# A change to a kernel

A Trainium2 kernel in Tile. Each change is traced through the code before it is run; then its result is given, and at the end why.

## The inputs

From the reference program:

~~~python
D_MODEL = 1024
BATCH = 1
SEQ = 512
DEPTH = 2
N_META = 16
S5_GROUP = 16
S5_GROUPS = D_MODEL // S5_GROUP
S5_STATE = 64
N_HEADS = 16
HEAD_DIM = D_MODEL // N_HEADS
D_FF = ((8 * D_MODEL + 3 * 256 - 1) // (3 * 256)) * 256
Q_BLOCK = 128
N_A_LAYERS = DEPTH // 2
N_B_LAYERS = DEPTH - N_A_LAYERS
RMS_EPS = 1e-6
DT_MIN = 1e-3
DT_MAX = 1e-1
kernel_name = "s5_yoco_stickbreaking_hybrid"
_drawn_inputs = setup_inputs
def setup_inputs(seed: int = 0) -> dict:
    key = jax.random.key(seed)
    ks = jax.random.split(key, 24)
    f32 = jnp.float32
    G, P, C = S5_GROUPS, S5_STATE, S5_GROUP
    HD = N_HEADS * HEAD_DIM
    x = jax.random.normal(ks[0], (BATCH, SEQ, D_MODEL), f32)
    meta_tokens = jax.random.normal(ks[1], (N_META, D_MODEL), f32)
    norm_mix = 1.0 + 0.02 * jax.random.normal(ks[2], (DEPTH, D_MODEL), f32)
    norm_ffn = 1.0 + 0.02 * jax.random.normal(ks[3], (DEPTH, D_MODEL), f32)
    n_idx = jnp.arange(P, dtype=f32)
    s5_a_re = -0.5 + 0.01 * jax.random.normal(ks[4], (N_A_LAYERS, G, P), f32)
    s5_a_im = math.pi * n_idx + 0.01 * jax.random.normal(ks[5], (N_A_LAYERS, G, P), f32)
    s5_log_dt = jax.random.uniform(ks[6], (N_A_LAYERS, G), f32, math.log(DT_MIN), math.log(DT_MAX))
    s5_b_re = jax.random.normal(ks[7], (N_A_LAYERS, G, P, C), f32) * (2 * C) ** -0.5
    s5_b_im = jax.random.normal(ks[8], (N_A_LAYERS, G, P, C), f32) * (2 * C) ** -0.5
    s5_c_re = jax.random.normal(ks[9], (N_A_LAYERS, G, C, P), f32) * P ** -0.5
    s5_c_im = jax.random.normal(ks[10], (N_A_LAYERS, G, C, P), f32) * P ** -0.5
    s5_d = jax.random.normal(ks[11], (N_A_LAYERS, D_MODEL), f32)
    s5_w_glu = jax.random.normal(ks[12], (N_A_LAYERS, D_MODEL, 2 * D_MODEL), f32) * D_MODEL ** -0.5
    norm_kv = 1.0 + 0.02 * jax.random.normal(ks[13], (D_MODEL,), f32)
    w_kv = jax.random.normal(ks[14], (D_MODEL, 2 * HD), f32) * D_MODEL ** -0.5
    w_q = jax.random.normal(ks[15], (N_B_LAYERS, D_MODEL, HD), f32) * D_MODEL ** -0.5
    w_o = jax.random.normal(ks[16], (N_B_LAYERS, HD, D_MODEL), f32) * HD ** -0.5
    w_ffn_in = jax.random.normal(ks[17], (DEPTH, D_MODEL, 2 * D_FF), f32) * D_MODEL ** -0.5
    w_ffn_out = jax.random.normal(ks[18], (DEPTH, D_FF, D_MODEL), f32) * D_FF ** -0.5
    norm_final = 1.0 + 0.02 * jax.random.normal(ks[19], (D_MODEL,), f32)
    return {"x": x, "meta_tokens": meta_tokens, "norm_mix": norm_mix, "norm_ffn": norm_ffn,
            "s5_a_re": s5_a_re, "s5_a_im": s5_a_im, "s5_log_dt": s5_log_dt,
            "s5_b_re": s5_b_re, "s5_b_im": s5_b_im, "s5_c_re": s5_c_re, "s5_c_im": s5_c_im,
            "s5_d": s5_d, "s5_w_glu": s5_w_glu, "norm_kv": norm_kv, "w_kv": w_kv,
            "w_q": w_q, "w_o": w_o, "w_ffn_in": w_ffn_in, "w_ffn_out": w_ffn_out,
            "norm_final": norm_final}
def setup_inputs(seed=0):
    import zlib
    import numpy as np
    out = dict(_drawn_inputs(seed))
    spreads = {}
    factors = {'norm_mix': 5.137,
     'norm_ffn': 2.989,
     's5_a_re': 8.0,
     'norm_kv': 4.878,
     'norm_final': 2.846}
    for name, (base, spread) in spreads.items():
        noise = np.random.default_rng([zlib.crc32(name.encode()), seed]).standard_normal(out[name].shape)
        drawn = base * np.exp(spread * noise) if base else spread * noise
        out[name] = __import__('jax').numpy.asarray(drawn.astype(out[name].dtype))
    for name, factor in factors.items():
        out[name] = (out[name] * factor).astype(out[name].dtype)
    return out
~~~

## The kernel

This version passes the check below. Parts that the changes do not touch are left out, as marked.

~~~python
import math
from contextlib import ExitStack
import numpy as np
import concourse.bass as bass
import concourse.tile as tile
from concourse import mybir
from concourse._compat import with_exitstack
F32 = mybir.dt.float32
F32R = mybir.dt.float32r
BF16 = mybir.dt.bfloat16
I32 = mybir.dt.int32
ACTF = mybir.ActivationFunctionType
ALU = mybir.AluOpType
PSUM = bass.MemoryType.PSUM
DRAM = bass.MemoryType.DRAM
D = 1024
KD = D // 128
NTOK = 528
NREAL = 512
T = 8
NCH = NTOK // T
NG = 64
NPAIR = NG // 2
NST = 64
CH = 16
NH = 16
AHEAD = 2
SQB = 6
PADW = (T - 1) * CH
GLU1 = (2, 2, 2, 3, 3, 3, 4, 4, 5, 5, 5, 6, 7)
FILLS = {3: (3, 3), 4: (5, 4), 5: (4, 4), 6: (5, 5), 7: (2, 3), 8: (2, 4), 9: (2, 5)}
N1F = len(GLU1)
PAIRS = (6, 0, 4, 1, 3, 2, 5, 7)
HD = 64
DFF = 2816
KF = DFF // 128
EPS = 1e-6
MAGIC = 12582912.0
G_MIX0, G_FFN0, G_KV, G_MIX1, G_FFN1, G_FIN, G_D = range(7)
OFF = {0: 0, 1: 128, 2: 256, 3: 384}
@with_exitstack
def trunk_kernel(ctx, tc, xu, xn, prm, octp, gvec, c_id, c_rev, c_i16, c_blk, c_mask,
# ... lines 43 to 45 left out
    base = ctx.enter_context(tc.tile_pool(name="base", bufs=1))
    raw_p = ctx.enter_context(tc.tile_pool(name="wraw", bufs=3))
    wh_p = ctx.enter_context(tc.tile_pool(name="wh", bufs=3))
    wl_p = ctx.enter_context(tc.tile_pool(name="wl", bufs=3))
    rs_p = ctx.enter_context(tc.tile_pool(name="rs", bufs=1))
    x_p = ctx.enter_context(tc.tile_pool(name="xs", bufs=1))
    dram = ctx.enter_context(tc.tile_pool(name="dram", bufs=1, space=DRAM))
    h = [base.tile([128, NTOK], F32, tag=f"h{k}", name=f"h{k}") for k in range(KD)]
    gv = base.tile([128, 7, KD], F32, tag="gv", name="gv")
    ident = base.tile([128, 128], F32, tag="ident", name="ident")
    ones = base.tile([128, 128], F32, tag="ones", name="ones")
    epsc = base.tile([128, 1], F32, tag="epsc", name="epsc")
    steps = []
    def add_w(src, n, kt):
        for f in range(n):
            k0 = 0
            while k0 < kt:
                nk = min(8, kt - k0)
                steps.append((src, f, k0, nk))
                k0 += nk
# ... lines 66 to 80 left out
    def w_load(n):
        while state["load"] <= min(n, len(steps) - 1):
            i = state["load"]
            src, f, k0, nk = steps[i]
            r = raw_p.tile([128, 8, 128], F32, tag="raw", name=f"raw{i}")
            sp.dma_start(out=r[:, 0:nk, :], in_=src[f, :, k0 * 128:(k0 + nk) * 128].rearrange("p (k m) -> p k m", m=128))
            raws[i] = r
            state["load"] += 1
    def w_split(n):
        while state["split"] <= min(n, len(steps) - 1):
# ... lines 91 to 96 left out
            else:
                wh = wh_p.tile([128, 8, 128], F32R, tag="wh", name=f"wh{i}")
                wl = wl_p.tile([128, 8, 128], F32R, tag="wl", name=f"wl{i}")
# ... lines 100 to 103 left out
    def w_next(ahead=AHEAD):
        i = state["use"]
        w_split(i + ahead)
        state["use"] += 1
        return splits.pop(i), steps[i][3], steps[i][2]
    def mm_steps(ps, xh, xl, cols, first=True, last=True, split_at=0, by_bank=False):
        (wh, wl), nk, k0 = w_next(AHEAD if split_at == 0 else AHEAD - 1)
        for k in range(nk):
# ... lines 112 to 121 left out
            yield
    def mm_tile(ps, xh, xl, cols, first=True, last=True):
        for _ in mm_steps([ps[:, 0], ps[:, 1]], xh, xl, cols, first, last):
            pass
    COLS_A = [(0, 0, 264), (1, 264, 264)]
    def x_tiles(n, lo=0, hi=KD, pre="x"):
        a = [x_p.tile([128, n], F32R, tag=f"{pre}h{k}", name=f"xh{k}") for k in range(lo, hi)]
        b = [x_p.tile([128, n], F32R, tag=f"{pre}l{k}", name=f"xl{k}") for k in range(lo, hi)]
        return a, b
    def split_x(k, xh, xl, n, gain):
        if gain is None:
            act.activation(out=xh[k], in_=h[k][:, 0:n], func=ACTF.Copy)
            dve.tensor_tensor(out=xl[k], in0=h[k][:, 0:n], in1=xh[k], op=ALU.subtract)
        else:
            g = gv[:, gain, k:k + 1]
            act.activation(out=xh[k], in_=h[k][:, 0:n], func=ACTF.Copy, scale=g)
            dve.scalar_tensor_tensor(out=xl[k], in0=h[k][:, 0:n], scalar=g, in1=xh[k], op0=ALU.mult, op1=ALU.subtract)
    def ssq_add(k, ssq, n, first):
        e = pool
        if first:
            e.tensor_tensor(out=ssq, in0=h[k][:, 0:n], in1=h[k][:, 0:n], op=ALU.mult)
        else:
            sq = rs_p.tile([128, NTOK], F32, tag="sq", name="sq")
            e.tensor_tensor(out=sq[:, 0:n], in0=h[k][:, 0:n], in1=h[k][:, 0:n], op=ALU.mult)
            e.tensor_tensor(out=ssq, in0=ssq, in1=sq[:, 0:n], op=ALU.add)
    def new_ssq(n):
        t = rs_p.tile([128, NTOK], F32, tag="ssq", name="ssq")
        return t[:, 0:n]
    def make_rstd(ps, ssq, n, tmp, mid=None):
        m = n // 2
        r = rs_p.tile([128, NTOK], F32, tag="rstd", name="rstd")
# ... lines 153 to 172 left out
    with ExitStack() as s5x:
        s5 = s5x.enter_context(tc.tile_pool(name="s5", bufs=1))
        psum = s5x.enter_context(tc.tile_pool(name="psA", bufs=3, space=PSUM))
        pstg = s5x.enter_context(tc.tile_pool(name="psS", bufs=1, space=PSUM))
        def bank2(name):
            return psum.tile([128, 2, 512], F32, tag="b2", name=name)
        def bank1(name):
            return pstg.tile([128, 512], F32, tag=name, name=name)
        ct = s5.tile([128, NPAIR, NCH], F32, tag="ct", name="ct")
        st = s5.tile([128, NPAIR, NCH], F32, tag="st", name="st")
        pr = s5.tile([128, 2, T + 1, NPAIR], F32, tag="pr", name="pr")
        y1 = s5.tile([128, T + 1, NPAIR, 2], F32, tag="y1", name="y1")
        y2 = s5.tile([128, T + 1, NPAIR, 2], F32, tag="y2", name="y2")
        m8 = s5.tile([128, NPAIR], F32, tag="m8", name="m8")
        rsu = s5.tile([128, NCH], F32, tag="rsu", name="rsu")
        dg = s5.tile([128, KD, CH], F32, tag="dg", name="dg")
        i16 = s5.tile([128, CH], F32, tag="i16", name="i16")
        phx = s5.tile([128, NCH, 24], I32, tag="parts", name="phx")
        phc = [s5.tile([128, NCH, 8], I32, tag="part3", name="phc0")] + [phx[:, :, 8 * j:8 * j + 8] for j in range(3)]
        pha = s5.tile([128, NCH, 8], F32, tag="part4", name="pha")
        hpi = s5.tile([128, 1], F32, tag="hpi", name="hpi")
        rev = s5.tile([NCH, NCH], F32, tag="rev", name="rev")
        io1 = s5x.enter_context(tc.tile_pool(name="io1", bufs=1))
        io2 = s5x.enter_context(tc.tile_pool(name="io2", bufs=2))
        io3 = s5x.enter_context(tc.tile_pool(name="io3", bufs=3))
        dect = [io1.tile([128, 4, NCH], F32, tag=f"dec{j}", name=f"dec{j}") for j in range(2)]
        for j in range(2):
            pool.memset(dect[j][:, :, 0:1], 0.0)
        opd, uu, ett_, oo, stg, vps, ysbs, es, es_b = {}, {}, {}, {}, {}, {}, {}, {}, {}
        def loads(o):
            p = io3.tile([128, 704], F32, tag="op", name="op")
            sp.dma_start(out=p, in_=octp[o])
            opd[o], uu[o] = p, h[o].rearrange("p (g c) -> p g c", g=8)
        def pb(o, comp):
            return pr[:, comp, 1:T, 4 * o:4 * o + 4].rearrange("p s a -> p a s").unsqueeze(3).to_broadcast([128, 4, T - 1, CH])
        def sc_stage(o):
            sc_ = bank1("sc")
            act.activation(out=sc_[:, 0:256], in_=opd[o][:, 192:448], func=ACTF.Copy)
            stg[o] = sc_
        def e_stage(o):
            p = opd[o]
            sb_ = bank1("sb")
            b_ = sb_[:, 0:128].rearrange("p (e q c) -> p e q c", e=2, q=4)
            dve.tensor_tensor(out=b_, in0=p[:, 0:128].rearrange("p (e q c) -> p e q c", e=2, q=4),
                              in1=p[:, 128:192].rearrange("p (q c) -> p q c", q=4).unsqueeze(1).to_broadcast([128, 2, 4, CH]), op=ALU.mult)
            et = io1.tile([128, 2, 4, T, CH], F32, tag="e", name="e")
            es[o], es_b[o] = et, b_
            n = T - 1
            def vb(e):
                return b_[:, e].unsqueeze(2).to_broadcast([128, 4, n, CH])
            ta = io1.tile([128, 4, n, CH], F32, tag="ta", name="ta")
            tb = io1.tile([128, 4, n, CH], F32, tag="tb", name="tb")
            dve.tensor_tensor(out=et[:, 0, :, 1:], in0=vb(0), in1=pb(o, 0), op=ALU.mult)
            yield
            dve.tensor_tensor(out=ta, in0=vb(1), in1=pb(o, 1), op=ALU.mult)
            pool.tensor_tensor(out=et[:, 0, :, 1:], in0=et[:, 0, :, 1:], in1=ta, op=ALU.subtract)
            yield
            dve.tensor_tensor(out=et[:, 1, :, 1:], in0=vb(0), in1=pb(o, 1), op=ALU.mult)
            yield
            dve.tensor_tensor(out=tb, in0=vb(1), in1=pb(o, 0), op=ALU.mult)
            pool.tensor_tensor(out=et[:, 1, :, 1:], in0=et[:, 1, :, 1:], in1=tb, op=ALU.add)
            yield
        def e_fin(o):
            b_ = es_b.pop(o)
            act.activation(out=es[o][:, :, :, 0, :], in_=b_, func=ACTF.Copy)
        def e_trans(o):
            et = es.pop(o)
            ep = bank2("ep")
            for e in range(2):
                for q in range(4):
                    pe.transpose(ep[:, e, 128 * q:128 * q + 128], et[:, e, q].rearrange("p s c -> p (s c)"), ident)
            ett = io1.tile([128, 2, 4, 128], F32, tag="et", name="et")
            for e in range(2):
                act.activation(out=ett[:, e], in_=ep[:, e].rearrange("p (q m) -> p q m", q=4), func=ACTF.Copy)
            ett_[o] = ett
        def v_mm(o):
            ett, u = ett_.pop(o), uu[o]
            vp = bank2("vp")
            for e in range(2):
                for g in range(8):
                    q, g2 = divmod(g, 2)
                    pe.matmul(vp[64 * g2:64 * g2 + 64, e, q * NCH:(q + 1) * NCH], lhsT=ett[:, e, q, 64 * g2:64 * g2 + 64],
                              rhs=u[:, g, :], start=True, stop=True)
            vps[o] = vp
        def u_stage(o):
            pool.tensor_tensor(out=uu[o], in0=uu[o], in1=rsu.unsqueeze(1).to_broadcast([128, 8, NCH]), op=ALU.mult)
        def dec_stage(o):
            act.activation(out=dect[o % 2][:, :, 1:], in_=m8[:, 4 * o:4 * o + 4].unsqueeze(2).to_broadcast([128, 4, NCH - 1]), func=ACTF.Copy)
        def drain(g):
            for _ in g:
                pass
        def weave(*gens):
            gens = list(gens)
            while gens:
                gens = [g for g in gens if next(g, 0) is None]
        with tc.tile_pool(name="init", bufs=1) as ini:
            def sm(tag, shape=(128, NPAIR), dt=F32):
                return ini.tile(list(shape), dt, tag=tag, name=tag)
# ... lines 271 to 283 left out
            def square(j):
                sq = ini.tile([128, 8, NCH], F32, tag=f"sq{j}", name="sq")
                act.activation(out=sq, in_=h[j].rearrange("p (g c) -> p g c", g=8), func=ACTF.Square)
                sqs.append(sq)
            def fold(j):
                for b in range(2):
                    pe.matmul(rps[:, b, 0:4 * NCH], lhsT=blk, rhs=sqs[j][:, 4 * b:4 * b + 4, :].rearrange("p g c -> p (g c)"),
                              start=(j == 0), stop=(j == KD - 1))
# ... lines 292 to 329 left out
            def ang_chain():
                dve.tensor_scalar(out=kq, in0=ang, scalar1=0.15915494309189535, scalar2=MAGIC, op0=ALU.mult, op1=ALU.add)
                yield
                dve.tensor_scalar(out=kq, in0=kq, scalar1=MAGIC, scalar2=None, op0=ALU.subtract)
                yield
                for c in (-6.28125, -0.0019350051879882812, -3.0199159819e-07):
                    dve.scalar_tensor_tensor(out=ang, in0=kq, scalar=c, in1=ang, op0=ALU.mult, op1=ALU.add)
                    yield
                dve.tensor_scalar(out=ang, in0=ang, scalar1=4294967296.0 / (2 * math.pi), scalar2=2147483520.0, op0=ALU.mult, op1=ALU.min)
                yield
                dve.tensor_scalar(out=ph[:, 1, :], in0=ang, scalar1=-2147483520.0, scalar2=None, op0=ALU.max)
                yield
# ... lines 342 to 345 left out
            def sincos():
                act.activation(out=sn, in_=ph, func=ACTF.Sin, scale=sc)
                act.activation(out=cs, in_=ph, func=ACTF.Abs)
                act.activation(out=cs, in_=cs, func=ACTF.Sin, scale=-sc, bias=hpi)
            def int_powers(p, cnt):
                w = p.shape[2]
                n = 2
                while n < cnt:
                    m = min(n, cnt - n)
                    pool.tensor_tensor(out=p[:, n, :], in0=p[:, n // 2, :], in1=p[:, n // 2, :], op=ALU.add)
                    if m > 1:
                        pool.tensor_tensor(out=p[:, n + 1:n + m, :], in0=p[:, 1:m, :],
                                           in1=p[:, n:n + 1, :].to_broadcast([128, m - 1, w]), op=ALU.add)
                    n += m
# ... lines 360 to 390 left out
            dec_stage(0)
            def tables(j):
                a = slice(8 * j, 8 * j + 8)
                act.activation(out=pha, in_=phc[j], func=ACTF.Abs)
                act.activation(out=ct[:, a], in_=pha.rearrange("p c a -> p a c"), func=ACTF.Sin, scale=-sc, bias=hpi)
                act.activation(out=st[:, a], in_=phc[j].rearrange("p c a -> p a c"), func=ACTF.Sin, scale=sc)
# ... lines 397 to 417 left out
            def f_chain():
                dve.tensor_scalar(out=am1, in0=pr[:, 0, 1, :], scalar1=1.0, scalar2=None, op0=ALU.subtract)
                a_i = pr[:, 1, 1, :]
                yield
                dve.tensor_tensor(out=fr, in0=am1, in1=are, op=ALU.mult)
                dve.tensor_tensor(out=t0, in0=a_i, in1=aim, op=ALU.mult)
                yield
                dve.tensor_tensor(out=fr, in0=fr, in1=t0, op=ALU.add)
                dve.tensor_tensor(out=fi, in0=a_i, in1=are, op=ALU.mult)
                yield
                dve.tensor_tensor(out=fr, in0=fr, in1=den, op=ALU.mult)
                dve.tensor_tensor(out=t0, in0=am1, in1=aim, op=ALU.mult)
                yield
                dve.tensor_tensor(out=fi, in0=fi, in1=t0, op=ALU.subtract)
                yield
                dve.tensor_tensor(out=fi, in0=fi, in1=den, op=ALU.mult)
                yield
            def fb(x):
                return x.unsqueeze(1).to_broadcast([128, T + 1, NPAIR])
            def q_chain():
                yield from f_chain()
                dve.tensor_tensor(out=qr, in0=pr[:, 0], in1=fb(fr), op=ALU.mult)
                yield
                dve.tensor_tensor(out=qt, in0=pr[:, 1], in1=fb(fi), op=ALU.mult)
                dve.tensor_tensor(out=qi, in0=pr[:, 0], in1=fb(fi), op=ALU.mult)
                yield
                dve.tensor_tensor(out=qr, in0=qr, in1=qt, op=ALU.subtract)
                dve.tensor_tensor(out=qt, in0=pr[:, 1], in1=fb(fr), op=ALU.mult)
                yield
                dve.tensor_tensor(out=qi, in0=qi, in1=qt, op=ALU.add)
            qr, qi, qt = (s5.tile([128, T + 1, NPAIR], F32, tag=("part5", "part6", "part4")[j], name=f"q{j}") for j in range(3))
            sc_stage(0)
            def e_rs():
                yield from e_stage(0)
                pool.tensor_copy(phx[:, 1, :], ph[:, T, 8:NPAIR])
                int_powers(phx, NCH)
                e_fin(0)
                yield from rs_chain()
# ... lines 456 to 460 left out
            for c0, c1 in ((0, 4), (4, NPAIR)):
                if c0:
                    tables(0)
                for g2 in range(2):
                    a = slice(64 * g2, 64 * g2 + 64)
                    act.activation(out=y1[0:64, :, c0:c1, g2], in_=qr[a, :, c0:c1], func=ACTF.Copy)
                    act.activation(out=y1[64:128, :, c0:c1, g2], in_=qi[a, :, c0:c1], func=ACTF.Copy, scale=-1.0)
                    act.activation(out=y2[0:64, :, c0:c1, g2], in_=qi[a, :, c0:c1], func=ACTF.Copy, scale=-1.0)
                    act.activation(out=y2[64:128, :, c0:c1, g2], in_=qr[a, :, c0:c1], func=ACTF.Copy, scale=-1.0)
            pool.tensor_tensor(out=dg, in0=i16.unsqueeze(1).to_broadcast([128, KD, CH]), in1=gv[:, G_D, :].unsqueeze(2).to_broadcast([128, KD, CH]), op=ALU.mult)
        oc = s5x.enter_context(tc.tile_pool(name="oct", bufs=1))
        oc2 = s5x.enter_context(tc.tile_pool(name="oct2", bufs=2))
        oc3 = s5x.enter_context(tc.tile_pool(name="oct3", bufs=3))
        mtile = [oc.tile([128, 8, 128], F32, tag=f"m{i}", name=f"m{i}") for i in range(2)]
        stile = [oc.tile([128, 4, 2, NCH + 1], F32, tag=f"s{i}", name=f"s{i}") for i in range(2)]
        zpad = oc.tile([128, PADW], F32, tag="zpad", name="zpad")
        pool.memset(zpad, 0.0)
        rdt = [dram.tile([CH, 8, PADW + T * CH], F32, tag=f"rd{i}", name=f"rd{i}") for i in range(2)]
        for i in range(2):
            sp.dma_start(out=rdt[i][:, :, 0:PADW].rearrange("c g k -> g c k"), in_=zpad)
            pool.memset(stile[i][:, :, :, 0:1], 0.0)
        zh, zl = x_tiles(NTOK)
        def o_stage(o):
            c_ = stg.pop(o)
            n = T + 1
            def xb(i):
                return c_[:, 128 * i:128 + 128 * i].rearrange("p (g c) -> p g c", g=8).unsqueeze(2).to_broadcast([128, 8, n, CH])
            def yb(y):
                return y[:, :, 4 * o:4 * o + 4, :].rearrange("p s q e -> p (q e) s").unsqueeze(3).to_broadcast([128, 8, n, CH])
            ot = oc3.tile([128, 8, n, CH], F32, tag="ot", name="ot")
            to = oc.tile([128, 8, n, CH], F32, tag="to", name="to")
            dve.tensor_tensor(out=ot, in0=xb(0), in1=yb(y1), op=ALU.mult)
            dve.tensor_tensor(out=to, in0=xb(1), in1=yb(y2), op=ALU.mult)
            pool.tensor_tensor(out=ot, in0=ot, in1=to, op=ALU.add)
            oo[o] = ot
        def r_mm(o):
            ot, p = oo[o], opd.pop(o)
            bb = p[:, 448:704].rearrange("p (g c) -> p g c", g=8)
            rp = bank2("rp")[:, 0]
            for q in range(4):
                for g2 in range(2):
                    pe.matmul(rp[32 * q:32 * q + 32, 0:128], lhsT=bb[:, 2 * q + g2, :],
                              rhs=ot[:, 2 * q + g2, 0:T, :].rearrange("p s c -> p (s c)"), start=(g2 == 0), stop=False)
                pe.matmul(rp[32 * q:32 * q + 32, 0:CH], lhsT=ident[:, 32 * q:32 * q + 32], rhs=dg[:, o, :], start=False, stop=True)
            rsb = oc.tile([128, T * CH], F32, tag="rsb", name="rsb")
            act.activation(out=rsb, in_=rp[:, 0:128], func=ACTF.Copy, scale=gv[:, G_MIX0, o:o + 1])
            return rsb
        def m_dma(o, rsb):
            rd = rdt[o % 2]
            sp.dma_start(out=rd[:, :, PADW:].rearrange("c g k -> g c k"), in_=rsb)
            src = bass.AP(rd.tensor, rd.offset, [[CH, T], [8 * (PADW + T * CH), CH], [PADW + T * CH, 8], [1, T * CH]])
            sp.dma_start(out=mtile[o % 2], in_=src)
        def rot(o):
# ... lines 514 to 518 left out
            def t4(tag):
                return oc.tile([128, 2, 4, NCH], F32, tag=tag, name=tag)
# ... lines 521 to 528 left out
            for e in range(2):
                dve.tensor_tensor_scan(out=w[:, e].rearrange("p a c -> p (a c)"), data0=dec.rearrange("p a c -> p (a c)"),
                                       data1=t1[:, e].rearrange("p a c -> p (a c)"), initial=0.0, op0=ALU.mult, op1=ALU.add)
            yield
            t1, t2 = t4("t1"), t4("t2")
            dve.tensor_tensor(out=t1, in0=w, in1=cb, op=ALU.mult)
            dve.tensor_tensor(out=t2, in0=w, in1=sb, op=ALU.mult)
            yield
            s = stile[o % 2]
            for g2 in range(2):
                a = slice(64 * g2, 64 * g2 + 64)
                dve.tensor_tensor(out=s[0:64, :, g2, 1:], in0=t1[a, 0], in1=t2[a, 1], op=ALU.subtract)
                dve.tensor_tensor(out=s[64:128, :, g2, 1:], in0=t1[a, 1], in1=t2[a, 0], op=ALU.add)
        def y_mm(o):
            u, ot, m, s = uu.pop(o), oo.pop(o), mtile[o % 2], stile[o % 2]
            yp = bank2("yp")
            ysb = oc.tile([NCH, T, 8, CH], F32, tag="ysb", name="ysb")
            for b in range(2):
                for g in range(4 * b, 4 * b + 4):
                    q, g2 = divmod(g, 2)
                    yo = yp[0:NCH, b, 128 * (g % 4):128 * (g % 4) + 128]
                    pe.matmul(yo, lhsT=u[:, g, :], rhs=m[:, g, :], start=True, stop=False)
                    pe.matmul(yo, lhsT=s[:, q, g2, 0:NCH], rhs=ot[:, g, 1:, :].rearrange("p s c -> p (s c)"), start=False, stop=True)
            for b in range(2):
                act.activation(out=ysb.rearrange("p t (b g) c -> p b g t c", b=2)[:, b], in_=yp[0:NCH, b].rearrange("p (g t c) -> p g t c", g=4, t=T), func=ACTF.Copy)
            ysbs[o] = ysb
        def z_out(o):
            ysb = ysbs.pop(o)
            zp = bank2("zp")
            for t in range(T - 1, -1, -1):
                s_ = T - 1 - t
                pe.transpose(zp[:, s_ // 4, (s_ % 4) * NCH:(s_ % 4 + 1) * NCH], ysb[:, t].rearrange("p g c -> p (g c)"), rev)
            zf = oc2.tile([128, NCH, T], F32, tag="zf", name="zf")
            for b in range(2):
                act.activation(out=zf.rearrange("p a s -> p s a")[:, 4 * b:4 * b + 4], in_=zp[:, b, 0:4 * NCH].rearrange("p (s a) -> p s a", s=4), func=ACTF.Gelu_apprx_tanh)
            zff = zf.rearrange("p a s -> p (a s)")
            act.activation(out=zh[o], in_=zff, func=ACTF.Copy)
            zfs[o] = zff
        def z_low(o):
            dve.tensor_tensor(out=zl[o], in0=zfs.pop(o), in1=zh[o], op=ALU.subtract)
        part, big = [], []
        zfs = {}
        def glu1():
            prev = None
            def evac():
                j = len(part)
                if j in (0, 2):
                    t = rs_p.tile([128, 2, 264], F32, tag=("sq", "rstd")[j // 2], name="part")
                elif j < 6:
                    t = x_p.tile([128, 2, 264], F32, tag={1: "sh0", 3: "sl0", 4: "sh1", 5: "sl1"}[j], name="part")
                elif j < 9:
                    if j == 6:
                        big.append(s5.tile([128, 3, 2, 264], F32, tag="parts", name="parts"))
                    t = big[0][:, j - 6]
                else:
                    t = s5.tile([128, 2, 264], F32, tag=f"part{j - 6}", name="part")
# ... lines 585 to 597 left out
        def fill(n):
            for _ in range(n):
                next(g1, None)
# ... lines 601 to 655 left out
        for j_, f in enumerate(PAIRS):
            sg = oc.tile([128, 2, 264], F32, tag=("t1", "t2", "w")[f % 3], name="sg")
# ... lines 658 to 691 left out
    def ffn(xh, xl, n, cols, ssq, gain_out, ssq_out, xo, extra=None, tail=None):
        m = n // 2
        with ExitStack() as fx:
            hp_ = fx.enter_context(tc.tile_pool(name="hid", bufs=1))
            ft = fx.enter_context(tc.tile_pool(name="ft", bufs=2))
            psum = [fx.enter_context(tc.tile_pool(name=f"psF{j}", bufs=2, space=PSUM)) for j in range(2)]
            def bank2(name, j):
                return psum[j].tile([128, 2, 512], F32, tag="b2", name=name)
            hh = [hp_.tile([128, n], F32R, tag=f"hh{k}", name=f"hh{k}") for k in range(KF)]
            hl = [hp_.tile([128, n], F32R, tag=f"hl{k}", name=f"hl{k}") for k in range(KF)]
            rstd = None
            for f in range(KF):
# ... lines 704 to 724 left out
                if rstd is None:
                    rp = bank2("rp", 1)
                    rstd = make_rstd([rp[:, 0], rp[:, 1]], ssq, n, [ft.tile([128, n], F32, tag=x, name=x) for x in ("g", "s")])
                rv = shp(rstd[:, 0:n])
                g_ = ft.tile([128, n], F32, tag="g", name="g")
                s_ = ft.tile([128, n], F32, tag="s", name="s")
# ... lines 731 to 761 left out
    with ExitStack() as ax:
        ac = ax.enter_context(tc.tile_pool(name="ac", bufs=1))
        qk = ax.enter_context(tc.tile_pool(name="qk", bufs=2))
        pj = ax.enter_context(tc.tile_pool(name="pj", bufs=3, space=PSUM))
        pz = ax.enter_context(tc.tile_pool(name="pz", bufs=2, space=PSUM))
        pw = ax.enter_context(tc.tile_pool(name="pw", bufs=2, space=PSUM))
        pp = ax.enter_context(tc.tile_pool(name="pp", bufs=1, space=PSUM))
        def bank(pool_, tag):
            return pool_.tile([128, 512], F32, tag=tag, name=tag)
        keep = ac.tile([128, 128], F32, tag="keep", name="keep")
        hide = rs_p.tile([128, NTOK], F32, tag="sq", name="hide")
# ... lines 773 to 775 left out
        qlz = [[ac.tile([128, NREAL], F32R, tag=f"qlz{e}{j}", name="qlz") for e in range(2)] for j in range(2)]
        vm = [ac.tile([128, 2, 128], F32R, tag=f"vm{j}", name="vm") for j in range(2)]
        wm = ac.tile([128, 512], F32R, tag="wm", name="wm")
# ... lines 779 to 783 left out
        for j in range(1, 4):
            th, tl = (ac.tile([128, 2, NREAL], F32R, tag=f"{t}{j}", name=f"{t}{j}") for t in ("xqh", "xql"))
            xqh += [th[:, k] for k in range(2)]
            xql += [tl[:, k] for k in range(2)]
        of = [ac.tile([128, NREAL], F32, tag=f"of{k}", name=f"of{k}") for k in range(KD)]
# ... lines 789 to 791 left out
        def scaled(ps, src_ps):
            dve.tensor_tensor(out=ps[:, 0:264], in0=src_ps[0][:, 0:264], in1=rb[0][:, 0:264], op=ALU.mult)
            dve.tensor_tensor(out=ps[:, 264:528], in0=src_ps[1][:, 0:264], in1=rb[0][:, 264:528], op=ALU.mult)
        def hold(it):
            next(it)
            for _ in it:
                yield
        def split_q(lo, hi):
            for k in range(lo, hi):
                split_x(k, xqh, xql, NREAL, G_MIX1)
        def proj_k(hp):
            ps = [bank(pj, "pj"), bank(pj, "pj")]
            it = hold(mm_steps(ps, kvh, kvl, COLS_A, split_at=5, by_bank=hp > 0))
            if not rb:
# ... lines 806 to 810 left out
                rb.append(make_rstd(rp, ssq2, NTOK, [ac.tile([128, NTOK], F32, tag=x, name=x) for x in ("kf", "ob")], lambda: split_q(6, KD)))
                act.preload_act_table_set("sigmoid_and_others")
            yield from it
            kf = ac.tile([128, NTOK], F32, tag="kf", name="kf")
            scaled(kf, ps)
            def piece(hh_):
                t = qk.tile([128, NTOK], F32R, tag=f"k{hh_}", name=f"k{hh_}")
                a, b = 64 * hh_, 64 - 64 * hh_
                act.activation(out=t[a:a + 64], in_=kf[a:a + 64], func=ACTF.Copy)
                dve.tensor_tensor(out=t[b:b + 64], in0=kf[a:a + 64], in1=t[a:a + 64], op=ALU.subtract)
                khl[2 * hp + hh_] = t
# ... lines 822 to 824 left out
        def proj_q(hp):
            ps = bank(pj, "pj")
            yield from hold(mm_steps([ps], xqh, xql, [(0, 0, NREAL)], split_at=1))
            qf = ac.tile([128, NTOK], F32, tag="kf", name="qf")[:, 0:NREAL]
            dve.scalar_tensor_tensor(out=qf, in0=ps, scalar=0.125, in1=rb[0][:, 0:NREAL], op0=ALU.mult, op1=ALU.mult)
            def piece(hh_):
                th = qk.tile([128, NREAL], F32R, tag=f"qh{hh_}", name=f"qh{hh_}")
                a, b = 64 * hh_, 64 - 64 * hh_
                act.activation(out=th[a:a + 64], in_=qf[a:a + 64], func=ACTF.Copy)
                act.activation(out=th[b:b + 64], in_=qf[a:a + 64], func=ACTF.Copy)
                tl = qlz[hp % 2][hh_]
                dve.tensor_tensor(out=tl[a:a + 64], in0=qf[a:a + 64], in1=th[a:a + 64], op=ALU.subtract)
                qhh[2 * hp + hh_], ql[2 * hp + hh_] = th, tl
# ... lines 838 to 840 left out
        def proj_v(hp):
# ... lines 842 to 850 left out
            vf = ac.tile([128, NTOK], F32, tag="kf" if hp else "ob", name="vf")
            scaled(vf, ps)
            def piece():
# ... lines 854 to 857 left out
                t = qk.tile([128, 4, 2, 128], F32R, tag="v", name="vhl")
# ... lines 859 to 871 left out
        BLOCKS = {0: [(0, 0, 0, 512, True)], 1: [(0, 1, 128, 400, True), (400, 0, 512, 16, False)],
                  2: [(0, 3, 384, 144, True), (144, 2, 256, 272, True)]}
        UN = (512, 416, 416)
        def att_z(hd, i):
# ... lines 876 to 882 left out
            be = qk.tile([128, n], F32, tag=f"be{i}", name=f"be{i}")
            ga = ac.tile([128, n], F32, tag=f"ga{i}", name=f"ga{i}")
            act.activation(out=ga, in_=z[:, 0:n], func=ACTF.Sigmoid, scale=-1.0)
            act.activation(out=be, in_=z[:, 0:n], func=ACTF.Sigmoid)
            def scan(c0, c1, init):
                m0 = 128 if c0 == 400 else 0
                dve.tensor_tensor_scan(out=ga[:, c0:c1], data0=ga[:, c0:c1], data1=hide[:, m0:m0 + c1 - c0], initial=init, op0=ALU.mult, op1=ALU.max)
# ... lines 890 to 907 left out
        def att_t(hd, gi):
            ca, cb, cc_ = (units[hd, i] for i in range(3))
            def src(kt, b):
                n = 128 if kt < 4 else 16
                if b == 0:
                    return ca[:, 128 * kt:128 * kt + n] if kt < 4 else cb[:, 400:416]
                if b == 1:
                    return cb[:, 128 * (kt - 1):128 * (kt - 1) + n]
                if b == 2:
                    return cc_[:, 144 + 128 * (kt - 2):144 + 128 * (kt - 2) + n]
                return cc_[:, 128 * (kt - 3):128 * (kt - 3) + n]
# ... lines 919 to 934 left out
            th = ac.tile([128, off], F32R, tag=f"wh{gi}", name="wth")
            tl = ac.tile([128, off], F32R, tag=f"wl{gi}", name="wtl")
# ... lines 937 to 939 left out
        def att_pv(hd):
            hp, hh_ = divmod(hd, 2)
            ps = bank(pp, "pv")
            t, m = vhl[hp]
            seq = [(kt, i) for kt in (3, 2, 1, 0, 4) for i in range(1 if kt == 4 else 2)]
            for j, (kt, i) in enumerate(seq):
                gi, off, n = wts[hd, kt]
                pe.matmul(ps[:, 0:n], lhsT=m[:, hh_, :] if kt == 4 else t[:, kt, hh_, :], rhs=wts[hd, "t", gi][i][:, off:off + n],
                          start=(j == 0), stop=(j == len(seq) - 1))
            ob = ac.tile([128, NTOK], F32, tag="ob", name="ob")[0:64, 0:NREAL]
            act.activation(out=ob, in_=ps[64:128], func=ACTF.Copy)
            dve.tensor_tensor(out=of[hp][64 * hh_:64 * hh_ + 64], in0=ps[0:64], in1=ob, op=ALU.add)
        def micro(w):
            ev = {}
            def put(hd, zs, ts, pv):
                for i, s_ in enumerate(zs):
                    ev.setdefault(s_, []).append(lambda i=i: att_z(hd, i))
                for g, s_ in enumerate(ts):
                    ev.setdefault(s_, []).append(lambda g=g: att_t(hd, g))
                if pv is not None:
                    ev.setdefault(pv, []).append(lambda: att_pv(hd))
# ... lines 961 to 973 left out
        def osplit(k):
            oh[k] = x_p.tile([128, NREAL], F32R, tag=f"xh{k}", name=f"oh{k}")
            ol[k] = x_p.tile([128, NREAL], F32R, tag=f"xl{k}", name=f"ol{k}")
            act.activation(out=oh[k], in_=of[k], func=ACTF.Copy)
            dve.tensor_tensor(out=ol[k], in0=of[k], in1=oh[k], op=ALU.subtract)
        def o_mm(wd, ps, k):
            wh, wl = wd[0]
            for j, (w, x) in enumerate(((wh, oh), (wh, ol), (wl, oh))):
                pe.matmul(ps, lhsT=w[:, k, :], rhs=x[k], start=(k == 0 and j == 0), stop=(k == KD - 1 and j == 2))
        def o_pre():
            def spare(j):
                return lambda: [ac.tile([128, 8, 128], F32R, tag=f"{t}{j}", name=t) for t in ("xqh", "xql")]
# ... lines 986 to 1001 left out
        def all_steps():
            for hp in range(KD):
                yield from proj_k(hp)
                if hp == 0:
                    yield from proj_v(hp)
                yield from proj_q(hp)
                if hp:
                    yield from proj_v(hp)
            yield from o_pre()
# ... lines 1011 to 1048 left out
    HN = NREAL // 2
    def tail(bank2, hh, hl):
        d = KD - 1
        fo = [x_p.tile([128, NREAL], F32, tag=f"xh{k}", name=f"fo{k}") for k in range(KD)]
# ... lines 1053 to 1055 left out
        sq7 = x_p.tile([128, NREAL], F32, tag="xl0", name="sq7")
        sml = x_p.tile([128, 16], F32, tag="xl2", name="sml")
        def cs(c):
            return slice(c * HN, c * HN + HN)
        def half(c, hooks):
            ps = banks[c][:, 0, 0:HN]
            for i, ((wh, wl), k, kk) in enumerate(seq):
                for fn in hooks.get(i, ()):
                    fn()
                for j, (w, x) in enumerate(((wh, hh), (wh, hl), (wl, hh))):
                    pe.matmul(ps, lhsT=w[:, k, :], rhs=x[kk][:, cs(c)], start=(i == 0 and j == 0), stop=(i == KF - 1 and j == 2))
        def add_sq(c):
            dve.tensor_tensor(out=h[d][:, cs(c)], in0=h[d][:, cs(c)], in1=banks[c][:, 0, 0:HN], op=ALU.add)
            act.activation(out=sq7[:, cs(c)], in_=h[d][:, cs(c)], func=ACTF.Square)
        def sums(c):
            rp = bank2("rp", c)
            for j in range(2):
                for q, t in enumerate((ssq4, sq7)):
                    pe.matmul(rp[:, 0, j:j + 1], lhsT=t[:, c * HN + 128 * j:c * HN + 128 * j + 128], rhs=ones[:, 0:1], start=(q == 0), stop=(q == 1))
            return rp
        def chain(c, rp):
            vv, tt, rr = (sml[:, 6 * c + 2 * j:6 * c + 2 * j + 2] for j in range(3))
            dve.tensor_scalar(out=vv, in0=rp[:, 0, 0:2], scalar1=1.0 / D, scalar2=EPS, op0=ALU.mult, op1=ALU.add)
            dve.tensor_scalar(out=tt.bitcast(I32), in0=vv.bitcast(I32), scalar1=1, scalar2=None, op0=ALU.logical_shift_right)
            dve.tensor_scalar(out=rr.bitcast(I32), in0=tt.bitcast(I32), scalar1=-1.0, scalar2=float(0x5F3759DF), op0=ALU.mult, op1=ALU.add)
            for _ in range(3):
                dve.tensor_tensor(out=tt, in0=rr, in1=rr, op=ALU.mult)
                dve.scalar_tensor_tensor(out=tt, in0=tt, scalar=-0.5, in1=vv, op0=ALU.mult, op1=ALU.mult)
                dve.scalar_tensor_tensor(out=rr, in0=tt, scalar=1.5, in1=rr, op0=ALU.add, op1=ALU.mult)
            return rr
        def spread(c, rr, rp):
            rb = rp[:, 1, 0:HN]
            for j in range(2):
                pe.matmul(rb[:, 128 * j:128 * j + 128], lhsT=rr[:, j:j + 1].to_broadcast([128, 128]), rhs=ident, start=True, stop=True)
            return rb
        def scale(c, k, r):
            dve.scalar_tensor_tensor(out=fo[k][:, cs(c)], in0=h[k][:, cs(c)], scalar=gv[:, G_FIN, k:k + 1], in1=r, op0=ALU.mult, op1=ALU.mult)
            q = sp if k % 2 else act
            q.dma_start(out=out[k][:, cs(c)], in_=fo[k][:, cs(c)])
        box = {}
        def h1():
            box["rp"] = sums(0)
            box["rr"] = chain(0, box["rp"])
        def h2():
            box["rb"] = spread(0, box["rr"], box["rp"])
# ... lines 1101 to 1114 left out
def _build(tc, *args):
    with tc.manual_schedule():
        trunk_kernel(tc, *args)
def _pack(i):
# ... lines 1119 to 1124 left out
    o["xn"] = c(tok[::-1].T.reshape(KD, 128, NTOK).transpose(1, 0, 2))
    def gp(m):
        m = m.reshape((NPAIR, 2, NST) + m.shape[2:])
        return m.transpose((1, 2, 0) + tuple(range(3, m.ndim))).reshape((128, NPAIR) + m.shape[3:])
    ldt = np.broadcast_to(a["s5_log_dt"][0][:, None], (NG, NST))
    o["prm"] = c(np.stack([gp(a["s5_a_re"][0]), gp(a["s5_a_im"][0]), gp(ldt)], 1))
    br, bi = a["s5_b_re"][0], a["s5_b_im"][0]
    cr, ci = a["s5_c_re"][0].transpose(0, 2, 1), a["s5_c_im"][0].transpose(0, 2, 1)
    g0 = np.broadcast_to(a["norm_mix"][0].reshape(NG, 1, CH), (NG, NST, CH))
    bw = np.stack([gp(br), gp(bi)], 1)
    gu = gp(g0)
    def dup(x, y):
        return np.concatenate([x.transpose(1, 0, 2), y.transpose(1, 0, 2)], 0)
    c1, c2, b2 = dup(cr, cr), dup(ci, ci), dup(br, bi)
    bb = np.zeros((128, NG, 2, CH), f)
    bb[:, 0::2, 0], bb[:, 1::2, 1] = b2[:, 0::2], b2[:, 1::2]
    o["octp"] = c(np.stack([np.concatenate([
        bw[:, :, 4 * k:4 * k + 4].reshape(128, 128), gu[:, 4 * k:4 * k + 4].reshape(128, 64),
        c1[:, 8 * k:8 * k + 8].reshape(128, 128), c2[:, 8 * k:8 * k + 8].reshape(128, 128),
        bb[:, 8 * k:8 * k + 8].reshape(128, 256)], 1) for k in range(KD)]))
    vecs = [a["norm_mix"][0], a["norm_ffn"][0], a["norm_kv"], a["norm_mix"][1], a["norm_ffn"][1], a["norm_final"], a["s5_d"][0]]
    o["gvec"] = c(np.stack([v.reshape(KD, 128).T for v in vecs], 1))
    o["c_id"] = np.eye(128, dtype=f)
    o["c_rev"] = c(np.eye(NCH, dtype=f)[::-1])
    o["c_i16"] = c(np.tile(np.eye(CH, dtype=f), (8, 1)))
    o["c_blk"] = c(np.kron(np.eye(T, dtype=f), np.ones((CH, CH), f)))
    q, k = np.meshgrid(np.arange(128), np.arange(128), indexing="ij")
    o["c_mask"] = c(np.stack([k > q, k <= q])).astype(f)
    def pw(w, order=None):
        kt, n = w.shape[0] // 128, w.shape[1] // 128
        p = w.reshape(kt, 128, n, 128).transpose(2, 1, 0, 3).reshape(n, 128, kt * 128)
        return c(p if order is None else p[order])
    def inter(n):
        return [j for f_ in range(n) for j in (f_, f_ + n)]
# ... lines 1159 to 1167 left out
_ORDER = ["xu", "xn", "prm", "octp", "gvec", "c_id", "c_rev", "c_i16", "c_blk", "c_mask",
          "w_glu", "w_in0", "w_out0", "w_kv", "w_q", "w_o", "w_in1", "w_out1"]
def kernel(**inputs):
# ... lines 1171 to 1177 left out
    for name in _ORDER:
        arrays[f"in_{name}"] = packed[name]
        args.append(nc.dram_tensor(f"in_{name}", packed[name].shape, _mybir.dt.float32, kind="ExternalInput").ap())
    args.append(nc.dram_tensor("out_0", (KD, 128, NREAL), _mybir.dt.float32, kind="ExternalOutput").ap())
# ... lines 1182 to 1187 left out
~~~

## The check

Each version is built for the chip and then run in the instruction-level simulator with its race detector on. The run must end, and the outputs must be finite and agree with the reference within bounds. A version can fail by a data race, a semaphore race, a deadlock, NaN or inf, wrong values, a read of memory that it has not written, or a refusal by the build. The simulator fills memory that was never written with NaN and refuses most reads of bytes that still belong to an earlier tile. Tile gives a tile its slot at its first write; tiles of one tag take their slots in the order in which the code first writes them, while other ready work may be reordered; a deadlock over slots is found when the kernel is built. The race detector takes semaphore waits and drains, with what follows from them, as order. Queue order serves between TensorE's matmuls and transposes, except in the row-tile case below; on another engine it does not order a compute instruction's write after an earlier compute instruction's read, whatever the distance. It also counts as data races, when nothing orders them, two engines on one PSUM bank and 32-partition quadrant, reads included; two matmuls from different row tiles of one tiling mode into one bank and quadrant; and two Pool instructions in which different Q7 cores both read or both write the same 16 partitions, the cores being counted from each operand's start partition. A wait on an engine's compute instruction covers its earlier compute instructions. Most reads of SBUF or PSUM bytes last written under another tensor's name are refused, padding included.

## Change 1, to the kernel above

~~~diff
--- before.py
+++ after.py
@@ -181,8 +181,7 @@
         ct = s5.tile([128, NPAIR, NCH], F32, tag="ct", name="ct")
         st = s5.tile([128, NPAIR, NCH], F32, tag="st", name="st")
         pr = s5.tile([128, 2, T + 1, NPAIR], F32, tag="pr", name="pr")
-        y1 = s5.tile([128, T + 1, NPAIR, 2], F32, tag="y1", name="y1")
-        y2 = s5.tile([128, T + 1, NPAIR, 2], F32, tag="y2", name="y2")
+        q3 = s5.tile([128, T + 1, KD, 3, 4], F32, tag="q3", name="q3")
         m8 = s5.tile([128, NPAIR], F32, tag="m8", name="m8")
         rsu = s5.tile([128, NCH], F32, tag="rsu", name="rsu")
         dg = s5.tile([128, KD, CH], F32, tag="dg", name="dg")
@@ -200,14 +199,15 @@
             pool.memset(dect[j][:, :, 0:1], 0.0)
         opd, uu, ett_, oo, stg, vps, ysbs, es, es_b = {}, {}, {}, {}, {}, {}, {}, {}, {}
         def loads(o):
-            p = io3.tile([128, 704], F32, tag="op", name="op")
+            p = io3.tile([128, 576], F32, tag="op", name="op")
             sp.dma_start(out=p, in_=octp[o])
             opd[o], uu[o] = p, h[o].rearrange("p (g c) -> p g c", g=8)
         def pb(o, comp):
             return pr[:, comp, 1:T, 4 * o:4 * o + 4].rearrange("p s a -> p a s").unsqueeze(3).to_broadcast([128, 4, T - 1, CH])
         def sc_stage(o):
             sc_ = bank1("sc")
-            act.activation(out=sc_[:, 0:256], in_=opd[o][:, 192:448], func=ACTF.Copy)
+            act.activation(out=sc_[:, 0:256].rearrange("p (i e x) -> p i e x", i=2, e=2),
+                           in_=opd[o][:, 192:320].rearrange("p (i x) -> p i x", i=2).unsqueeze(2).to_broadcast([128, 2, 2, 64]), func=ACTF.Copy)
             stg[o] = sc_
         def e_stage(o):
             p = opd[o]
@@ -434,6 +434,10 @@
                 yield
             def fb(x):
                 return x.unsqueeze(1).to_broadcast([128, T + 1, NPAIR])
+            def q4(t):
+                return t.rearrange("p s (o q) -> p s o q", q=4)
+            def qv(k):
+                return q3[:, :, :, k, :]
             def q_chain():
                 yield from f_chain()
                 dve.tensor_tensor(out=qr, in0=pr[:, 0], in1=fb(fr), op=ALU.mult)
@@ -441,10 +445,11 @@
                 dve.tensor_tensor(out=qt, in0=pr[:, 1], in1=fb(fi), op=ALU.mult)
                 dve.tensor_tensor(out=qi, in0=pr[:, 0], in1=fb(fi), op=ALU.mult)
                 yield
-                dve.tensor_tensor(out=qr, in0=qr, in1=qt, op=ALU.subtract)
+                dve.tensor_tensor(out=qv(0), in0=q4(qr), in1=q4(qt), op=ALU.subtract)
+                act.activation(out=qv(2), in_=qv(0), func=ACTF.Copy, scale=-1.0)
                 dve.tensor_tensor(out=qt, in0=pr[:, 1], in1=fb(fr), op=ALU.mult)
                 yield
-                dve.tensor_tensor(out=qi, in0=qi, in1=qt, op=ALU.add)
+                dve.scalar_tensor_tensor(out=qv(1), in0=q4(qi), scalar=-1.0, in1=q4(qt), op0=ALU.mult, op1=ALU.subtract)
             qr, qi, qt = (s5.tile([128, T + 1, NPAIR], F32, tag=("part5", "part6", "part4")[j], name=f"q{j}") for j in range(3))
             sc_stage(0)
             def e_rs():
@@ -458,21 +463,13 @@
             u_stage(0)
             v_mm(0)
             drain(e_stage(1))
-            for c0, c1 in ((0, 4), (4, NPAIR)):
-                if c0:
-                    tables(0)
-                for g2 in range(2):
-                    a = slice(64 * g2, 64 * g2 + 64)
-                    act.activation(out=y1[0:64, :, c0:c1, g2], in_=qr[a, :, c0:c1], func=ACTF.Copy)
-                    act.activation(out=y1[64:128, :, c0:c1, g2], in_=qi[a, :, c0:c1], func=ACTF.Copy, scale=-1.0)
-                    act.activation(out=y2[0:64, :, c0:c1, g2], in_=qi[a, :, c0:c1], func=ACTF.Copy, scale=-1.0)
-                    act.activation(out=y2[64:128, :, c0:c1, g2], in_=qr[a, :, c0:c1], func=ACTF.Copy, scale=-1.0)
+            tables(0)
             pool.tensor_tensor(out=dg, in0=i16.unsqueeze(1).to_broadcast([128, KD, CH]), in1=gv[:, G_D, :].unsqueeze(2).to_broadcast([128, KD, CH]), op=ALU.mult)
         oc = s5x.enter_context(tc.tile_pool(name="oct", bufs=1))
         oc2 = s5x.enter_context(tc.tile_pool(name="oct2", bufs=2))
         oc3 = s5x.enter_context(tc.tile_pool(name="oct3", bufs=3))
         mtile = [oc.tile([128, 8, 128], F32, tag=f"m{i}", name=f"m{i}") for i in range(2)]
-        stile = [oc.tile([128, 4, 2, NCH + 1], F32, tag=f"s{i}", name=f"s{i}") for i in range(2)]
+        stile = [oc.tile([128, 2, 4, NCH + 1], F32, tag=f"s{i}", name=f"s{i}") for i in range(2)]
         zpad = oc.tile([128, PADW], F32, tag="zpad", name="zpad")
         pool.memset(zpad, 0.0)
         rdt = [dram.tile([CH, 8, PADW + T * CH], F32, tag=f"rd{i}", name=f"rd{i}") for i in range(2)]
@@ -485,22 +482,22 @@
             n = T + 1
             def xb(i):
                 return c_[:, 128 * i:128 + 128 * i].rearrange("p (g c) -> p g c", g=8).unsqueeze(2).to_broadcast([128, 8, n, CH])
-            def yb(y):
-                return y[:, :, 4 * o:4 * o + 4, :].rearrange("p s q e -> p (q e) s").unsqueeze(3).to_broadcast([128, 8, n, CH])
+            def yb(k):
+                return q3[:, :, o, k:k + 2, :].rearrange("p s k q -> p (k q) s").unsqueeze(3).to_broadcast([128, 8, n, CH])
             ot = oc3.tile([128, 8, n, CH], F32, tag="ot", name="ot")
             to = oc.tile([128, 8, n, CH], F32, tag="to", name="to")
-            dve.tensor_tensor(out=ot, in0=xb(0), in1=yb(y1), op=ALU.mult)
-            dve.tensor_tensor(out=to, in0=xb(1), in1=yb(y2), op=ALU.mult)
+            dve.tensor_tensor(out=ot, in0=xb(0), in1=yb(0), op=ALU.mult)
+            dve.tensor_tensor(out=to, in0=xb(1), in1=yb(1), op=ALU.mult)
             pool.tensor_tensor(out=ot, in0=ot, in1=to, op=ALU.add)
             oo[o] = ot
         def r_mm(o):
             ot, p = oo[o], opd.pop(o)
-            bb = p[:, 448:704].rearrange("p (g c) -> p g c", g=8)
+            bb = p[:, 320:576].rearrange("p (r c) -> p r c", r=8)
             rp = bank2("rp")[:, 0]
             for q in range(4):
-                for g2 in range(2):
-                    pe.matmul(rp[32 * q:32 * q + 32, 0:128], lhsT=bb[:, 2 * q + g2, :],
-                              rhs=ot[:, 2 * q + g2, 0:T, :].rearrange("p s c -> p (s c)"), start=(g2 == 0), stop=False)
+                for e in range(2):
+                    pe.matmul(rp[32 * q:32 * q + 32, 0:128], lhsT=bb[:, 2 * q + e, :],
+                              rhs=ot[:, 4 * e + q, 0:T, :].rearrange("p s c -> p (s c)"), start=(e == 0), stop=False)
                 pe.matmul(rp[32 * q:32 * q + 32, 0:CH], lhsT=ident[:, 32 * q:32 * q + 32], rhs=dg[:, o, :], start=False, stop=True)
             rsb = oc.tile([128, T * CH], F32, tag="rsb", name="rsb")
             act.activation(out=rsb, in_=rp[:, 0:128], func=ACTF.Copy, scale=gv[:, G_MIX0, o:o + 1])
@@ -535,22 +532,24 @@
             dve.tensor_tensor(out=t2, in0=w, in1=sb, op=ALU.mult)
             yield
             s = stile[o % 2]
-            for g2 in range(2):
-                a = slice(64 * g2, 64 * g2 + 64)
-                dve.tensor_tensor(out=s[0:64, :, g2, 1:], in0=t1[a, 0], in1=t2[a, 1], op=ALU.subtract)
-                dve.tensor_tensor(out=s[64:128, :, g2, 1:], in0=t1[a, 1], in1=t2[a, 0], op=ALU.add)
+            dve.tensor_tensor(out=s[:, 0, :, 1:], in0=t1[:, 0], in1=t2[:, 1], op=ALU.subtract)
+            dve.tensor_tensor(out=s[:, 1, :, 1:], in0=t1[:, 1], in1=t2[:, 0], op=ALU.add)
         def y_mm(o):
             u, ot, m, s = uu.pop(o), oo.pop(o), mtile[o % 2], stile[o % 2]
             yp = bank2("yp")
             ysb = oc.tile([NCH, T, 8, CH], F32, tag="ysb", name="ysb")
+            def yo(g):
+                return yp[0:NCH, g % 2, 128 * (g // 2):128 * (g // 2) + 128]
+            for g in range(8):
+                pe.matmul(yo(g), lhsT=u[:, g, :], rhs=m[:, g, :], start=(g < 2), stop=False)
+            for q in range(4):
+                for e in range(2):
+                    for g2 in range(2):
+                        a = slice(64 * g2, 64 * g2 + 64)
+                        pe.matmul(yo(2 * q + g2), lhsT=s[a, e, q, 0:NCH], rhs=ot[a, 4 * e + q, 1:, :].rearrange("p s c -> p (s c)"),
+                                  start=False, stop=(q == 3 and e == 1))
             for b in range(2):
-                for g in range(4 * b, 4 * b + 4):
-                    q, g2 = divmod(g, 2)
-                    yo = yp[0:NCH, b, 128 * (g % 4):128 * (g % 4) + 128]
-                    pe.matmul(yo, lhsT=u[:, g, :], rhs=m[:, g, :], start=True, stop=False)
-                    pe.matmul(yo, lhsT=s[:, q, g2, 0:NCH], rhs=ot[:, g, 1:, :].rearrange("p s c -> p (s c)"), start=False, stop=True)
-            for b in range(2):
-                act.activation(out=ysb.rearrange("p t (b g) c -> p b g t c", b=2)[:, b], in_=yp[0:NCH, b].rearrange("p (g t c) -> p g t c", g=4, t=T), func=ACTF.Copy)
+                act.activation(out=ysb.rearrange("p t (q b) c -> p b q t c", b=2)[:, b], in_=yp[0:NCH, b].rearrange("p (g t c) -> p g t c", g=4, t=T), func=ACTF.Copy)
             ysbs[o] = ysb
         def z_out(o):
             ysb = ysbs.pop(o)
@@ -1133,15 +1132,14 @@
     g0 = np.broadcast_to(a["norm_mix"][0].reshape(NG, 1, CH), (NG, NST, CH))
     bw = np.stack([gp(br), gp(bi)], 1)
     gu = gp(g0)
-    def dup(x, y):
-        return np.concatenate([x.transpose(1, 0, 2), y.transpose(1, 0, 2)], 0)
-    c1, c2, b2 = dup(cr, cr), dup(ci, ci), dup(br, bi)
-    bb = np.zeros((128, NG, 2, CH), f)
-    bb[:, 0::2, 0], bb[:, 1::2, 1] = b2[:, 0::2], b2[:, 1::2]
+    cw = np.stack([gp(cr), gp(ci)], 1)
+    bb = np.zeros((128, NPAIR, 2, 2, CH), f)
+    for g2 in range(2):
+        for e in range(2):
+            bb[64 * g2:64 * g2 + 64, :, e, g2] = bw[64 * g2:64 * g2 + 64, e]
     o["octp"] = c(np.stack([np.concatenate([
         bw[:, :, 4 * k:4 * k + 4].reshape(128, 128), gu[:, 4 * k:4 * k + 4].reshape(128, 64),
-        c1[:, 8 * k:8 * k + 8].reshape(128, 128), c2[:, 8 * k:8 * k + 8].reshape(128, 128),
-        bb[:, 8 * k:8 * k + 8].reshape(128, 256)], 1) for k in range(KD)]))
+        cw[:, :, 4 * k:4 * k + 4].reshape(128, 128), bb[:, 4 * k:4 * k + 4].reshape(128, 256)], 1) for k in range(KD)]))
     vecs = [a["norm_mix"][0], a["norm_ffn"][0], a["norm_kv"], a["norm_mix"][1], a["norm_ffn"][1], a["norm_final"], a["s5_d"][0]]
     o["gvec"] = c(np.stack([v.reshape(KD, 128).T for v in vecs], 1))
     o["c_id"] = np.eye(128, dtype=f)
~~~

### Trace

1. The diff, hunk by hunk.
- `y1`, `y2` (2 × 9·32·2·4 = 4608 B) are replaced by `q3` [128, 9, 8, 3, 4] (3456 B), pool `s5`.
- `loads`: tile `op` goes from 704 to 576 columns.
- `sc_stage`: ScalarE copies `opd[o][:, 192:320]`, repeated over e, into bank `sc` columns 0:256.
- `q4`, `qv` are added; `q_chain` writes `q3` slots 0, 2, 1, with one new ScalarE copy.
- The loop of ScalarE copies into `y1`/`y2` is removed; `tables(0)` stays.
- `stile` becomes [128, 2, 4, 67], same bytes.
- `o_stage`: `yb(k)` reads `q3[:, :, o, k:k + 2, :]`.
- `r_mm`: `bb` from columns 320:576; `ot` row `4 * e + q`.
- `rot`: two full-partition writes of `s`.
- `y_mm`: 8 matmuls with K=128, then 16 with K=64, into two banks of `yp`; new `ysb` view.
- `_pack`: `cw`, `bb`, `octp`.

2. Do the packed columns match the readers? The widths are 128 + 64 + 128 + 256 = 576, equal to the tile. `cw` is [128, 2, 32, 16], and the slice gives (i, q, c) at 192:320. Partition p = 64·g2 + state, for group 2·pair + g2, by `gp`. `bb[:, 4k:4k+4]` is (q, e, g2, c) at 320:576; `r=8` gives row 2q+e with 32 columns (g2, c). `bw[64*g2:64*g2+64, e]` has shape [64, 32, 16], as does its target. The offsets agree.

3. `sc_stage`: the output is [128, 2, 2, 64] fp32 in PSUM, a 4-byte write by ScalarE; the input has a zero step on e. Columns 128i + 64e + 16q + c hold cr (i=0) or ci (i=1). `xb(i)` reads 128i:128i+128 as g = 4e+q. All 256 columns read are written, and the tag `sc` with `bufs=1` is unchanged.

4. `q3` contents. Slot 0 = qr − qt = Re Q. Slot 2 = −Re Q. Slot 1 = (qi · −1) − qt = −Im Q. Each `qv(k)` is [128, 9, 8, 4] with steps 96, 12, 1; `q4` splits 32 pairs into (8, 4), pair = 4o+q. All 864 elements per partition are written under the name `q3`. Both VectorE inputs start at partition 0.

5. Is the new ScalarE copy ordered? It reads `qv(0)` after the VectorE write and writes `qv(2)`; the VectorE write of `qv(1)` touches other bytes. Tile draws the read-after-write wait from the access history of `q3`, and `o_stage` reads the same tile after all three writes. `Copy` is in every table set, so no extra set is needed.

6. What went with the removed copies? They were the last readers of `qr`, `qi`. `qt` has tag `part4`, shared with `pha`; its last reader was and remains the final line of `q_chain`. `tables(0)` still writes `pha` after that line in program order, so the slot order of `part4` holds. The lines that drain `q_chain` are partly left out. `part5`, `part6` are released earlier, which adds no cycle.

7. `o_stage` values. `yb(0)` merges (k q) with steps 4 and 1, which gives step 1, count 8: e=0 is Re Q, e=1 is −Im Q. `yb(1)`: e=0 is −Im Q, e=1 is −Re Q. So `ot[:, q]` = cr·Qr − ci·Qi and `ot[:, 4+q]` = −cr·Qi − ci·Qr. These are the old partitions 0:64 and 64:128, now along the free axis. For o=7, k=1 the last offset is 8·96 + 7·12 + 4 + 7 = 863, inside 864.

8. `r_mm`. For q=0: `bb[:, 0]` holds br, nonzero in columns g2 on partitions 64·g2 only, times `ot[:, 0]`; `bb[:, 1]` holds bi, times `ot[:, 4]`. Output row (g2, c) sums br·Re − bi·Im over the 64 states of group g2, as before. For q=3: rows 6, 7 and `ot` rows 3, 7. Each q has its own quadrant with `start=(e == 0)`, K=128 throughout. The row order of `rsb` is unchanged, so `m_dma` sees the same data.

9. `rot`. `s[:, 0]` = Re and `s[:, 1]` = Im on partitions (g2, state), shapes [128, 4, 66]. `pool.memset(stile[i][:, :, :, 0:1], 0.0)` still covers column 0 of all 2 × 4 rows, so `s[a, e, q, 0:NCH]` is fully written.

10. `y_mm` accumulation bits. `yo(g)` is bank g%2, columns 128·(g//2). g=0 and g=1 carry `start=True` and clear the bits of banks 0 and 1 over quadrants 0–2 (66 partitions). g=2 to 7 write columns 128:256, 256:384, 384:512 with the bits clear, so they overwrite. This is the first idiom that the Trainium skill, "PSUM — Partial Sum Buffer", gives for groups in one bank: the flag on the first matmul only, with disjoint columns. The 16 later matmuls find the bits set and add. `stop` falls on q=3, e=1, the last write of each bank; that page says the last flag changes nothing on the chip. Whether the builder checks start and stop pairing per output region, the Trainium skill does not say.

11. Do row tiles collide? For q=0, e=0: g2=0 uses rows 0:64 into `yo(0)`, bank 0; g2=1 uses rows 64:128 into `yo(1)`, bank 1. In general (2q+g2)%2 = g2, so bank 0 receives only row tile 0 and bank 1 only row tile 64. `lhsT` and `rhs` both start at 64·g2, and the output starts at partition 0, legal tile positions. The K=128 matmuls into the same banks belong to another tiling mode; the check counts only "different row tiles of one tiling mode", and queue order serves otherwise.

12. Can a K=64 matmul of another octet meet these in a reused slot? `v_mm`, `r_mm`, `e_trans` and `z_out` use K=128, 128, 128 and 66. A later `yp` has the same bank-to-row-tile map, and a reused `b2` slot waits on the evacuation of the earlier tile. The two banks lie in one tile `yp`, two banks wide, each b a separate 2 KiB row segment.

13. Values and evacuation. Group 2q+g2 gets Re s·`ot[q]` + Im s·`ot[4+q]` over its 64 states, the old sum in two halves. Bank b column block q holds group 2q+b; the view "p t (q b) c -> p b q t c" puts it at `ysb` index 2q+b. For b=1, q=3 that is 7. All 8 groups are written, so `z_out` reads the old layout. Each ScalarE read follows the last matmul into its bank through Tile's waits on `yp`.

14. Space shrinks: 1152 B in `s5`, 3 × 512 B in `io3`; PSUM tags are unchanged. The kernel's DRAM shapes come from `packed[name].shape`. The octet loop is left out, and a use of `y1` left unchanged there would not appear in the diff.

15. Weighing. The values agree at every stage traced, and no new read lacks a writer. The riskiest new access is the pair of K=64 matmuls from row tiles 0 and 64, closed by `yp[0:NCH, g % 2, ...]` with `yo(2 * q + g2)`. Next is `start=(g < 2)`, closed by the cleared bits and disjoint columns. The remaining risk is a builder check on the flags, which the printed lines cannot show. The forecast is a pass.

Verdict before the run: it passes the check (chance of passing: 80 in 100).

### Result

The version passed the check. It also gave the right result on a Trainium2 chip.

## Why change 1 passed

A near version failed with a data race:

~~~text
PsumBankConflict: PSUM bank conflict (core 0): PE WRITE(yp_547) and the earlier PE WRITE(yp_547) both use PSUM bank 4, partitions 0-31, and nothing orders them: the earlier instruction is PE instruction #97 and engine PE is only synchronized with PE instructions through #60. PSUM collision: two Tensor Engine matmuls from different row tiles (stationary operands at SBUF partitions 0 and 64, tiling mode 64x128) write the same PSUM bank quadrant (partitions 0-65 and 0-65) without ordering. The PE array runs different row tiles of one tiling mode concurrently; on trn2 this is NRT error 1004 (PSUM_COLLISION) at 4 or more fp32 columns per matmul and silently wrong sums at 1-2 columns.
[cut]
~~~

From that version to this one:

~~~diff
--- before.py
+++ after.py
@@ -540,7 +540,7 @@
             ysb = oc.tile([NCH, T, 8, CH], F32, tag="ysb", name="ysb")
             def yo(g):
-                return yp[0:NCH, g // 4, 128 * (g % 4):128 * (g % 4) + 128]
+                return yp[0:NCH, g % 2, 128 * (g // 2):128 * (g // 2) + 128]
             for g in range(8):
-                pe.matmul(yo(g), lhsT=u[:, g, :], rhs=m[:, g, :], start=(g % 4 == 0), stop=False)
+                pe.matmul(yo(g), lhsT=u[:, g, :], rhs=m[:, g, :], start=(g < 2), stop=False)
             for q in range(4):
                 for e in range(2):
@@ -548,7 +548,7 @@
                         a = slice(64 * g2, 64 * g2 + 64)
                         pe.matmul(yo(2 * q + g2), lhsT=s[a, e, q, 0:NCH], rhs=ot[a, 4 * e + q, 1:, :].rearrange("p s c -> p (s c)"),
-                                  start=False, stop=(e == 1))
+                                  start=False, stop=(q == 3 and e == 1))
             for b in range(2):
-                act.activation(out=ysb.rearrange("p t (b g) c -> p b g t c", b=2)[:, b], in_=yp[0:NCH, b].rearrange("p (g t c) -> p g t c", g=4, t=T), func=ACTF.Copy)
+                act.activation(out=ysb.rearrange("p t (q b) c -> p b q t c", b=2)[:, b], in_=yp[0:NCH, b].rearrange("p (g t c) -> p g t c", g=4, t=T), func=ACTF.Copy)
             ysbs[o] = ysb
         def z_out(o):
~~~

The version holds because of the bank map in `y_mm`: `yp[0:NCH, g % 2, 128 * (g // 2):128 * (g // 2) + 128]`. The 16 new matmuls take `lhsT=s[a, e, q, 0:NCH]` with `a = slice(64 * g2, 64 * g2 + 64)`, so they run on row tiles 0 and 64. The Trainium skill, "PSUM — Partial Sum Buffer", states the rule, and the check and the message agree: two matmuls from different row tiles of one tiling mode must not write one bank and quadrant unordered. Since (2q+g2) % 2 = g2, the 64-row matmuls into each bank of `yp` come from one row tile only.

The near version used `g // 4`. There `yo(0)` (row tile 0) and `yo(1)` (row tile 64) both lie in the first bank of `yp`, partitions 0-65. This fits the message: `yp_547`, stationary operands at partitions 0 and 64, mode 64x128. These two, at q=0 and e=0, are likely the pair. The kernel before the change had the same bank map, written as `yp[0:NCH, b, ...]` with `g` in `range(4 * b, 4 * b + 4)`, but all its matmuls there spanned 128 rows.

The new map needs companions. `start=(g < 2)` flags the first matmul of each bank, so columns 128:512 find clear bits and are overwritten. The view "p t (q b) c" returns group 2q+b to its place. The chip run gave the right result.

The trace in hindsight. The forecast was right. Step 11 decided it: (2q+g2) % 2 = g2 keeps row tiles 0 and 64 in separate banks, the very conflict that the near version met. Steps 10 and 13 closed the start flags and the `ysb` view.

The doubt of steps 10 and 15, a builder check on start and stop pairing, is settled: the build accepted a `stop` on the last matmul of each bank. Step 6 rested on the left-out lines that drain `q_chain`, step 14 on the left-out octet loop, and step 12 on printed matmuls only, with `glu1` partly left out; the pass shows no fault there.

To carry over. When a change splits a 128-row matmul into 64-row matmuls with operands at partitions 0 and 64, work out the PSUM bank of each output and check that no bank and quadrant receives both row tiles unordered. After the bank map changes, recheck which matmul comes first in each bank and the view that evacuates it.
